# A change to a kernel

A Trainium2 kernel in Tile for eight cores. Each change is traced through the code before it is run; then its result is given, and at the end why.

## The inputs

From the reference program:

~~~python
D_MODEL = 2048
BATCH = 1
SEQ = 256
DEPTH = 1
D_MIX = D_MODEL
D_GMLP = D_MIX // 2
GMLP_GROUPS = 8
GMLP_GROUP_DIM = D_GMLP // GMLP_GROUPS
GMLP_CHUNK = 128
D_MLSTM = D_MIX - D_GMLP
MLSTM_HEADS = 4
MLSTM_HEAD_DIM = D_MLSTM // MLSTM_HEADS
MLSTM_CHUNK = 128
CONV_WIDTH = 4
PEER_HEADS = 8
PEER_N_KEYS = 128
PEER_N_EXPERTS = PEER_N_KEYS * PEER_N_KEYS
PEER_QUERY_DIM = 256
PEER_HALF_DIM = PEER_QUERY_DIM // 2
PEER_TOPK = 16
PEER_TOKEN_BLOCK = 128
N_MOD = 6
EPS = 1e-6
IN_COLS = 2 * D_GMLP + 4 * D_MLSTM + 2 * MLSTM_HEADS
IN_SPLITS = (D_GMLP, 2 * D_GMLP, 2 * D_GMLP + 2 * D_MLSTM,
             2 * D_GMLP + 3 * D_MLSTM, 2 * D_GMLP + 4 * D_MLSTM)
kernel_name = "hybrid_gmlp_mlstm_peer_block"
_drawn_inputs = setup_float32
def setup_float32(seed: int = 0) -> dict:
    key = jax.random.key(0)
    ks = jax.random.split(key, 24)
    nrm = jax.random.normal
    D, H, dh = D_MODEL, MLSTM_HEADS, MLSTM_HEAD_DIM
    b_gates = jnp.concatenate(
        [0.1 * nrm(ks[6], (DEPTH, H)),
         jnp.linspace(3.0, 6.0, H)[None, :] + 0.1 * nrm(ks[7], (DEPTH, H))], axis=-1)
    return {
        "x": nrm(ks[0], (BATCH, SEQ, D)),
        "c": nrm(ks[1], (BATCH, D)),
        "ada_w": nrm(ks[2], (DEPTH, D, N_MOD * D)) * (0.5 * D ** -0.5),
        "ada_b": 0.02 * nrm(ks[3], (DEPTH, N_MOD * D)),
        "norm_mix_g": 1.0 + 0.02 * nrm(ks[4], (DEPTH, D)),
        "w_in": nrm(ks[5], (DEPTH, D, IN_COLS)) * D ** -0.5,
        "b_gates": b_gates,
        "conv_w": nrm(ks[8], (DEPTH, CONV_WIDTH, 2 * D_MLSTM)) * CONV_WIDTH ** -0.5,
        "conv_b": 0.02 * nrm(ks[9], (DEPTH, 2 * D_MLSTM)),
        "gmlp_norm_g": 1.0 + 0.02 * nrm(ks[10], (DEPTH, GMLP_GROUPS, GMLP_GROUP_DIM)),
        "gmlp_w_spatial": nrm(ks[11], (DEPTH, GMLP_GROUPS, GMLP_CHUNK, GMLP_CHUNK)) * (0.5 * GMLP_CHUNK ** -0.5),
        "gmlp_b_spatial": 1.0 + 0.02 * nrm(ks[12], (DEPTH, GMLP_GROUPS, GMLP_CHUNK)),
        "mlstm_norm_g": 1.0 + 0.02 * nrm(ks[13], (DEPTH, H, dh)),
        "w_out": nrm(ks[14], (DEPTH, D_MIX, D)) * D_MIX ** -0.5,
        "norm_ffn_g": 1.0 + 0.02 * nrm(ks[15], (DEPTH, D)),
        "peer_w_query": nrm(ks[16], (DEPTH, D, PEER_HEADS * PEER_QUERY_DIM)) * D ** -0.5,
        "peer_sub_keys_1": nrm(ks[17], (DEPTH, PEER_N_KEYS, PEER_HALF_DIM)) * PEER_HALF_DIM ** -0.5,
        "peer_sub_keys_2": nrm(ks[18], (DEPTH, PEER_N_KEYS, PEER_HALF_DIM)) * PEER_HALF_DIM ** -0.5,
        "peer_expert_down": nrm(ks[19], (DEPTH, PEER_N_EXPERTS, D)) * D ** -0.5,
        "peer_expert_up": nrm(ks[20], (DEPTH, PEER_N_EXPERTS, D)) * PEER_HEADS ** -0.5,
        "final_norm_g": 1.0 + 0.02 * nrm(ks[21], (D,)),
    }
def setup_float32(seed=0):
    import zlib
    import numpy as np
    out = dict(_drawn_inputs(seed))
    spreads = {}
    factors = {'ada_b': 2.924,
     'norm_mix_g': 8.0,
     'conv_b': 200.0,
     'gmlp_norm_g': 64.0,
     'gmlp_b_spatial': 24.904,
     'mlstm_norm_g': 200.0,
     'norm_ffn_g': 50.392,
     'final_norm_g': 7.368,
     'conv_w': 8.0}
    for name, (base, spread) in spreads.items():
        noise = np.random.default_rng([zlib.crc32(name.encode()), seed]).standard_normal(out[name].shape)
        drawn = base * np.exp(spread * noise) if base else spread * noise
        out[name] = __import__('jax').numpy.asarray(drawn.astype(out[name].dtype))
    for name, factor in factors.items():
        out[name] = (out[name] * factor).astype(out[name].dtype)
    return out
def setup_inputs():
    return {k: jnp.asarray(v).astype(jnp.bfloat16) for k, v in setup_float32(0).items()}
~~~

## The kernel

This version passes the check below. Parts that the changes do not touch are left out, as marked.

~~~python
import concourse.bass as bass
from concourse import mybir
F32 = mybir.dt.float32
BF = mybir.dt.bfloat16
U32 = mybir.dt.uint32
A = mybir.AluOpType
AF = mybir.ActivationFunctionType
X = mybir.AxisListType.X
GROUPS = [list(range(8))]
EPS = 1e-6
def input_shard_spec():
    eight = ("core_a", "core_b", "hbm")
# ... lines 13 to 21 left out
def kernel(tc, ins, outs):
# ... lines 23 to 28 left out
    vhd = vp // 2
    ds = bass.ds
# ... lines 31 to 34 left out
    P = persist.__enter__()
# ... lines 36 to 41 left out
    def acc():
        return PS.tile([128, 512], F32, name="acc", tag="acc")
    def tpb():
        return TP.tile([128, 1024], BF, name="tpt", tag="tpt")
    mid_cm = tc.tile_pool(name="mid", bufs=1)
    M = mid_cm.__enter__()
    ph1_cm = tc.tile_pool(name="ph1", bufs=1)
    P1 = ph1_cm.__enter__()
    SYNC = mybir.DependencyInfo(mybir.DependencyClass.Sync, mybir.DependencyReason.DATA)
    chain = []
    def bulk(out, in_, depth=4):
        d = nc.sync.dma_start(out=out, in_=in_)
        if len(chain) >= depth:
            tc.add_manual_dep(d.ins, chain[-depth].ins.name, SYNC, reason="bounded loads in flight")
        chain.append(d)
        return d
    dma = nc.sync.dma_start
    gdma = nc.gpsimd.dma_start
    vec = M.tile([32, 128], BF, name="vec")
    vec2 = M.tile([34, 128], BF, name="vec2")
    nc.scalar.dma_start(out=vec[0:16, :], in_=ins["c"][0].rearrange("(k q) -> k q", q=128))
    nc.scalar.dma_start(out=vec[16:32, :], in_=ins["norm_mix_g"][0].rearrange("(k q) -> k q", q=128))
    nc.scalar.preload_act_table_set("gelu_and_others")
    x_sb = P1.tile([128, 2, 2048], BF, name="x_sb", tag="xh")
    for i in range(2):
        bulk(x_sb[:, i, :], ins["x"][0, i * 128:(i + 1) * 128, :])
    ada_v = ins["ada_w"][0].rearrange("(k p) (j n) -> p k j n", p=128, j=6)
    ada1 = []
    for q in range(4):
        t = STG.tile([128, 4, 2, 256], BF, name="ada", tag="dn")
        for j in range(2):
            bulk(t[:, :, j, :], ada_v[:, 4 * q:4 * q + 4, j, ds(pid * 256, 256)])
        ada1.append(t)
    ones_f = P.tile([128, 128], F32, name="ones_f")
    nc.gpsimd.memset(ones_f[:], 1.0)
    id_f = P.tile([128, 128], F32, name="id_f")
    nc.gpsimd.affine_select(out=id_f[:], in_=ones_f[:], pattern=[[-1, 128]], compare_op=A.is_equal, fill=0.0,
                            base=0, channel_multiplier=1)
    id_b = P.tile([128, 128], BF, name="id_b")
    nc.vector.tensor_copy(id_b[:], id_f[:])
    nhalf = P.tile([128, 2], F32, name="nhalf")
    nc.vector.memset(nhalf[:], -0.5)
# ... lines 84 to 88 left out
    ghd = gpid // 2
    w_in = ins["w_in"][0].rearrange("(k p) n -> p k n", p=128)
    WG8 = P1.tile([128, 16, 8], BF, name="WG8")
    gdma(out=vec2[0:12, :],
         in_=ins["ada_b"][0].rearrange("(j n) -> j n", j=6)[:, ds(gpid * 256, 256)].rearrange("j (h q) -> j h q", q=128))
    gdma(out=vec2[12:28, :],
         in_=ins["conv_w"][0].rearrange("t (a n) -> t a n", a=2)[:, :, ds(ghd * 256, 256)].rearrange(
             "t a (h q) -> t a h q", q=128))
# ... lines 97 to 112 stand in the diff
    bulk(WG8[:], w_in[:, :, 6144:6152])
    wload(WQ, hd * 256 + 2048, 256)
    wload(WK, hd * 256 + 3072, 256)
    wload(WV, hd * 256 + 4096, 256)
    wload(WVG, pid * 128 + 1024, 128)
    wload(WU, pid * 128, 128)
    wload(WO, pid * 128 + 5120, 128)
    ada2 = P.tile([128, 4, 16, 256], BF, name="ada2", tag="dT1")
    wout = P.tile([128, 16, 256], BF, name="wout", tag="wo")
    wqt = P.tile([128, 16, 258], BF, name="wq", tag="wq")
    wq = wqt[:].rearrange("p a b -> p (a b)")[:, 0:4096].rearrange("p (a b) -> p a b", a=16)
    for j in range(4):
        for q in range(4):
            bulk(ada2[:, j, 4 * q:4 * q + 4, :], ada_v[:, 4 * q:4 * q + 4, j + 2, ds(pid * 256, 256)])
        if j == 1:
            for q in range(4):
                bulk(wout[:, 4 * q:4 * q + 4, :],
                     ins["w_out"][0].rearrange("(k p) n -> p k n", p=128)[:, 4 * q:4 * q + 4, :])
    for q in range(4):
        bulk(wq[:, 4 * q:4 * q + 4, :], ins["peer_w_query"][0].rearrange("(k p) n -> p k n", p=128)[:, 4 * q:4 * q + 4, :])
    down_v = ins["peer_expert_down"][0].rearrange("(b p) d -> b p d", p=128)
    up_v = ins["peer_expert_up"][0].rearrange("(b p) d -> p b d", p=128)
    mall = M.tile([128, 8, 4], F32, name="mall")
    yall = P.tile([128, 2, 8, 256], BF, name="yall", tag="ya")
    sfall = P.tile([128, 8, 2], F32, name="sfall")
    xse = P.tile([128, 16, 130], F32, name="xse", tag="xa")
# ... lines 139 to 163 stand in the diff
        nc.gpsimd.tensor_tensor(dst, dst, nhalf[:, 0:dst.shape[1]], A.pow)
    def bcast_cols(cols, name, pool):
        p = acc()
        for i in range(2):
            d = pool.tile([128, 128], F32, name=name + "d%d" % i)
            nc.vector.tensor_scalar_mul(d[:], ones_f[:], cols[:, i:i + 1])
            nc.tensor.matmul(p[:, i * 128:(i + 1) * 128], lhsT=d[:], rhs=id_f[:], start=True, stop=True)
# ... lines 171 to 177 stand in the diff
    gdma(out=x_own[:], in_=ins["x"][0].rearrange("(i p) d -> p i d", p=128)[:, :, ds(gpid * 256, 256)])
    keys = M.tile([128, 2, 128], BF, name="keys")
    gdma(out=keys[:, 0, :], in_=ins["peer_sub_keys_1"][0])
    gdma(out=keys[:, 1, :], in_=ins["peer_sub_keys_2"][0])
    def xgroup(g):
        t = tpb()
        for kk in range(4):
            k = 4 * g + kk
            for i in range(2):
                nc.tensor.transpose(t[:, kk * 256 + i * 128:kk * 256 + (i + 1) * 128],
                                    x_sb[:, i, k * 128:(k + 1) * 128], id_b[:])
        return t
    def xscale(g, t):
        nc.vector.tensor_tensor(xr[:, 4 * g:4 * g + 4, :], t[:].rearrange("p (a b) -> p a b", a=4),
                                rxb[:, None, :].to_broadcast([128, 4, 256]), A.mult)
    t0_ = xgroup(0)
# ... lines 194 to 210 stand in the diff
    nc.vector.tensor_reduce(mod1[:], mp1[:, 0:8].rearrange("p (m z) -> p m z", z=2), X, A.add)
# ... lines 212 to 217 stand in the diff
    gb_bc = M.tile([128, 128], BF, name="gb_bc")
    gdma(out=gb_bc[:], in_=ins["gmlp_b_spatial"][0, 0:1, :].partition_broadcast(128))
    mg_bc = M.tile([128, 128], BF, name="mg_bc")
    mg_flat = ins["mlstm_norm_g"].rearrange("a h d -> a (h d)")
    gdma(out=mg_bc[:], in_=mg_flat[:, ds(gpid * 128, 128)].partition_broadcast(128))
    fg_bc = P.tile([128, 256], BF, name="fg_bc")
    gdma(out=fg_bc[:], in_=ins["final_norm_g"].rearrange("(a n) -> a n", a=1)[:, ds(gpid * 256, 256)].partition_broadcast(128))
# ... lines 225 to 227 left out
                            base=0, channel_multiplier=-1)
    nc.gpsimd.affine_select(out=wsp[:], in_=wsp[:], pattern=[[-1, 128]], compare_op=A.is_ge, fill=0.0, base=0,
                            channel_multiplier=1)
    iota_b = M.tile([128, 128], BF, name="iota_b")
    nc.gpsimd.iota(iota_b[:], pattern=[[1, 128]], base=0, channel_multiplier=0, allow_small_or_imprecise_dtypes=True)
    iota16 = P.tile([128, 16], F32, name="iota16")
# ... lines 234 to 242 stand in the diff
            nc.tensor.transpose(txo[:, j * 256 + i * 128:j * 256 + (i + 1) * 128], x_own[:, i, j * 128:(j + 1) * 128],
                                id_b[:])
    xoT = P.tile([128, 2, 256], F32, name="xoT")
    nc.scalar.copy(xoT[:].rearrange("p a b -> p (a b)"), txo[:, 0:512])
    tk = tpb()
    for j in range(2):
        nc.tensor.transpose(tk[:, j * 128:(j + 1) * 128], keys[:, j, :], id_b[:])
    keysT = P.tile([128, 2, 128], BF, name="keysT")
    nc.scalar.copy(keysT[:].rearrange("p a b -> p (a b)"), tk[:, 0:256])
    am = M.tile([128, 8, 2], F32, name="am")
    nc.vector.tensor_scalar_add(am[:], mall[:, :, 2:4], 1.0)
    nc.vector.tensor_mul(am[:], am[:], vT[:, 16:32].rearrange("p (a b) -> p a b", b=2))
    h = P1.tile([128, 16, 256], BF, name="h", tag="xh")
    for k in range(16):
        c, j = k // 2, k % 2
        if k % 5 in (0, 2, 4):
            nc.vector.tensor_scalar(h[:, k, :], xr[:, k, :], am[:, c, j:j + 1], mall[:, c, j:j + 1], A.mult, A.add)
        else:
            nc.scalar.activation(h[:, k, :], xr[:, k, :], AF.Identity, bias=mall[:, c, j:j + 1],
                                 scale=am[:, c, j:j + 1])
    def projT(dst, W, col):
        for k in range(16):
            nc.tensor.matmul(dst, lhsT=W[:, k, col], rhs=h[:, k, :], start=(k == 0), stop=(k == 15))
    def projN(dst, W, i):
        for k in range(16):
            nc.tensor.matmul(dst, lhsT=h[:, k, i * 128:(i + 1) * 128], rhs=W[:, k, :], start=(k == 0), stop=(k == 15))
    post = P1.tile([128, 4096], F32, name="post", tag="xr")
    used = [0]
    def carve(n, rows=128):
# ... lines 272 to 298 stand in the diff
    def qsrc(m):
        return (pQ if m < 2 else pK)[:, (m % 2) * 256:(m % 2) * 256 + 256]
    def conv_id(m):
        nc.scalar.activation(cva[m], qsrc(m), AF.Identity, bias=wT[:, 28 + m:29 + m], scale=wT[:, 24 + m:25 + m])
    def conv_tap(m):
        for sft in range(1, 4):
            w = wT[:, 12 + 4 * (3 - sft) + m:13 + 4 * (3 - sft) + m]
            nc.vector.scalar_tensor_tensor(cva[m][:, sft:], qsrc(m)[:, 0:256 - sft], w, cva[m][:, sft:], A.mult, A.add)
    conv_id(0)
    conv_id(1)
    nc.vector.scalar_tensor_tensor(lf, frow, 0.0, af, A.min, A.subtract)
    nc.vector.tensor_tensor_scan(Brow, ones_row[:], lf, 0.0, A.mult, A.add)
    nc.vector.tensor_sub(rrow, irow, Brow)
    nc.vector.tensor_tensor_scan(Mrow, rrow, rrow, 0.0, A.max, A.max)
    nc.vector.tensor_add(BM, Brow, Mrow)
    conv_tap(0)
# ... lines 315 to 320 stand in the diff
        nc.tensor.matmul(pM[:, 256 + i:257 + i], lhsT=rrow[:, sl], rhs=ones_row[:, 0:1], start=True, stop=True)
        nc.tensor.matmul(pM[:, 258 + i:259 + i], lhsT=BM[:, sl], rhs=neg_row[:, 0:1], start=True, stop=True)
    nc.tensor.matmul(pM[:, 0:256], lhsT=neg_row[:], rhs=Mrow, start=True, stop=True)
# ... lines 324 to 330 stand in the diff
    nc.scalar.activation(emn[:], rcol[:, 2:4], AF.Exp)
    Wt = M.tile([128, 384], F32, name="Wt")
    nc.vector.scalar_tensor_tensor(Wt[:, 0:256], pM[:, 0:256], rcol[:, 0:1], maskadd[:], A.add, A.add)
    nc.vector.scalar_tensor_tensor(Wt[:, 256:384], pM[:, 128:256], rcol[:, 1:2], maskadd[:, 0:128], A.add, A.add)
    nc.scalar.activation(Wt[:], Wt[:], AF.Exp)
# ... lines 336 to 343 stand in the diff
    pS = acc()
    for dd in range(2):
        nc.tensor.matmul(pS[:, 0:256], lhsT=qk[:, 2 + dd, 0:128], rhs=qk[:, dd, :], start=(dd == 0), stop=(dd == 1))
# ... lines 347 to 362 stand in the diff
    vn = M.tile([128, 2, 128], BF, name="vn")
    for i in range(2):
        nc.vector.scalar_tensor_tensor(vn[:, i, :], vg[:, i, :], ssv[:, i:i + 1], gg_bc[:], A.mult, A.mult)
    tw = tpb()
    nc.tensor.transpose(tw[:, 0:128], wsp[:], id_b[:])
    wspT = M.tile([128, 128], BF, name="wspT")
    nc.scalar.copy(wspT[:], tw[:, 0:128])
    pA = [acc(), acc()]
# ... lines 371 to 382 stand in the diff
    for i in range(2):
# ... lines 384 to 390 stand in the diff
    nc.gpsimd.tensor_tensor(fac[:], fac[:], nhalf[:], A.pow)
    yT = [P.tile([128, 256], BF, name="yT%d" % z) for z in range(2)]
    ygt = M.tile([128, 2, 128], F32, name="ygt")
    nc.vector.tensor_tensor(ygt[:], pm[:, 0:256].rearrange("p (a b) -> p a b", a=2),
# ... lines 395 to 401 stand in the diff
    for i in range(2):
# ... lines 403 to 427 stand in the diff
    af2 = P.tile([128, 2], F32, name="af2")
    nc.vector.tensor_scalar_add(af2[:], mod2[:, 4:6], 1.0)
# ... lines 430 to 453 stand in the diff
    cc_cm.__exit__(None, None, None)
    xb = xse[:].bitcast(BF)
    sfv = sfall[:].rearrange("p a b -> p (a b)")
    nc.vector.tensor_copy(xb[:, :, 0], sfv)
    nc.vector.tensor_sub(xb[:, :, 1], sfv, xb[:, :, 0])
    downT = [P.tile([128, 16, 1024], BF, name="downT%d" % z, tag="dT%d" % z) for z in range(2)]
    up = P2.tile([128, 16, 2048], BF, name="up")
    dns = {}
# ... lines 462 to 468 stand in the diff
            t = tpb()
            for kk in range(8):
                k = hh * 8 + kk
                nc.tensor.transpose(t[:, kk * 128:(kk + 1) * 128], dn[:, k * 128:(k + 1) * 128], id_b[:])
            dstv = downT[b // 8][:, hh * 8:(hh + 1) * 8, (b % 8) * 128:(b % 8 + 1) * 128]
            srcv = t[:].rearrange("p (a b) -> p a b", a=8)
            if engs[hh] == "v":
# ... lines 476 to 494 stand in the diff
    for b in range(4):
        load(b)
    px2 = acc()
    for i in range(2):
        for j in range(2):
            nc.tensor.transpose(px2[:, i * 256 + j * 128:i * 256 + (j + 1) * 128], x2[:, j, i * 128:(i + 1) * 128],
                                id_f[:])
# ... lines 502 to 509 stand in the diff
    pq = [acc(), acc()]
    qT = P2.tile([128, 2, 256], BF, name="qT")
    sqc = P2.tile([128, 2], F32, name="sqc")
    sqb = P2.tile([128, 2, 128], BF, name="sqb")
    for j in range(2):
# ... lines 515 to 530 stand in the diff
        for j in range(2):
            nc.tensor.matmul(ps_[:, j * 128:(j + 1) * 128], lhsT=qT[:, j, i * 128:(i + 1) * 128], rhs=keysT[:, j, :],
                             start=True, stop=True)
        S = P2.tile([128, 2, 128], F32, name="S", tag="S%d" % i)
# ... lines 535 to 540 stand in the diff
    pall = P2.tile([128, 3, 256], BF, name="pall", tag="pl")
    cc_cm = tc.collective(replica_groups=GROUPS, sems=7,
                          shared_outs=[pall[:], rc[:, 0, 0], rc[:, 0, 1], rc[:, 1, 0], rc[:, 1, 1], fa[:, 0], fa[:, 1]])
    cc = cc_cm.__enter__()
    def topk(i):
        S = Ss[i]
        v = P2.tile([128, 2, 16], F32, name="v%d" % i)
# ... lines 548 to 608 stand in the diff
        for i in range(2):
            dst = pp[0][0:16, z * 256 + i * 128:z * 256 + (i + 1) * 128] if z < 2 else pp[1][0:16, i * 128:(i + 1) * 128]
            nc.tensor.transpose(dst, pick[:, i, z * 16:(z + 1) * 16], id_f[:])
    nc.vector.tensor_copy(pmsg[:, 0:2, :].rearrange("p a b -> p (a b)"), pp[0][0:16, :])
    nc.vector.tensor_copy(pmsg[:, 2, :], pp[1][0:16, 0:256])
# ... lines 614 to 625 stand in the diff
        tsl = slice(i * 128, (i + 1) * 128)
        if i == 0:
            oh1s[i] = P2.tile([128, 16, 128], BF, name="oh10")
        else:
            oh1s[i] = P.tile([128, 16, 128], BF, name="oh11", tag="xa")
        oh1 = oh1s[i]
        for e in range(16):
            nc.vector.tensor_scalar(oh1[:, e, :], pall[:, 0, tsl], loc16[:, e:e + 1], None, A.is_equal)
        nc.vector.tensor_tensor(oh1[:], oh1[:], pall[:, 2, None, tsl].to_broadcast([128, 16, 128]), A.mult)
    def second_onehot(i, e0, e1):
        if i not in o2s:
            o2s[i] = P.tile([128, 128, 128], BF, name="oh2%d" % i, tag="dT%d" % i)
        for e in range(e0, e1):
# ... lines 639 to 664 stand in the diff
        if i not in ybs:
            ybs[i] = STG.tile([128, 2, 8, 128], BF, name="ybi", tag="dn")
        py = acc()
        for b in range(16):
            nc.tensor.matmul(py[:].rearrange("p (c q) -> p c q", c=8), lhsT=act[:, b, i * 128:(i + 1) * 128],
                             rhs=up[:, b, :].rearrange("p (c n q) -> p n c q", c=8, n=4)[:, n], start=(b == 0),
                             stop=(b == 15))
        dst = ybs[i][:, n // 2, :, (n % 2) * 64:(n % 2 + 1) * 64]
        if n % 2 == 0 or i == 0:
            nc.scalar.copy(dst, py[:].rearrange("p (c q) -> p c q", c=8))
        else:
            nc.vector.tensor_copy(dst, py[:].rearrange("p (c q) -> p c q", c=8))
# ... lines 677 to 680 left out
    x3s = [P2.tile([128, 256], F32, name="x3%d" % i, tag="S%d" % i) for i in range(2)]
    fss = [P2.tile([128, 2], F32, name="fss%d" % i) for i in range(2)]
    def sum_y(i, hf):
        pr = acc()
        sl = slice(hf * 128, (hf + 1) * 128)
        for r in range(8):
            nc.tensor.matmul(pr[:, 0:128], lhsT=id_b[:], rhs=rc[:, i, hf, r, :], start=(r == 0), stop=(r == 7))
# ... lines 688 to 694 stand in the diff
        nc.vector.tensor_add(fmsg[i][:, 128:129], fss[i][:, 0:1], fss[i][:, 1:2])
        cc.remote_dma_broadcast_einops(fa[:, i], fmsg[i][:], remote_sem=cc.sems[5 + i], repeat="R p f -> S p R f")
        cc.wait_inc(cc.sems[5 + i], 16, acquire=[fa[:, i]])
    def last(i):
        ro = P2.tile([128, 1], F32, name="ro%d" % i)
        nc.vector.tensor_reduce(ro[:], fa[:, i, :, 128], X, A.add)
        rsqrt_mean(ro[:], ro[:], 2048.0)
# ... lines 702 to 722 stand in the diff
    send_x(0)
    second(1, 1)
    send_y(1, 0)
    second(1, 2)
    last(0)
# ... lines 728 to 737 left out
~~~

## The check

Each version is built for the chip and then run in the instruction-level simulator with its race detector on. The run must end, and the outputs must be finite and agree with the reference within bounds. A version can fail by a data race, a semaphore race, a deadlock, NaN or inf, wrong values, a read of memory that it has not written, or a refusal by the build. The simulator fills memory that was never written with NaN and refuses most reads of bytes that still belong to an earlier tile. Tile gives a tile its slot at its first write; tiles of one tag take their slots in the order in which the code first writes them, while other ready work may be reordered; a deadlock over slots is found when the kernel is built.

## Change 1, to the kernel above

~~~diff
--- before.py
+++ after.py
@@ -97,16 +97,15 @@
     gdma(out=vec2[28:32, :],
          in_=ins["conv_b"][0].rearrange("(a n) -> a n", a=2)[:, ds(ghd * 256, 256)].rearrange("a (h q) -> a h q", q=128))
     gdma(out=vec2[32:34, :], in_=ins["norm_ffn_g"][0][ds(gpid * 256, 256)].rearrange("(h q) -> h q", q=128))
-    bgt = M.tile([33, 1], BF, name="bgt")
-    gdma(out=bgt[0:1, :], in_=ins["b_gates"][0:1, ds(ghd, 1)])
-    gdma(out=bgt[32:33, :], in_=ins["b_gates"][0:1, ds(ghd + 4, 1)])
+    bgt = M.tile([1, 2], BF, name="bgt")
+    gdma(out=bgt[:, 0:1], in_=ins["b_gates"][0:1, ds(ghd, 1)])
+    gdma(out=bgt[:, 1:2], in_=ins["b_gates"][0:1, ds(ghd + 4, 1)])
     WQ = P1.tile([128, 16, 256], BF, name="WQ")
     WK = P1.tile([128, 16, 256], BF, name="WK")
     WV = P1.tile([128, 16, 256], BF, name="WV")
     WU = P1.tile([128, 16, 128], BF, name="WU")
     WVG = P1.tile([128, 16, 128], BF, name="WVG")
     WO = P1.tile([128, 16, 128], BF, name="WO")
-    WG = P1.tile([128, 16, 33], BF, name="WG")
     def wload(W, off, n):
         for q in range(4):
             bulk(W[:, 4 * q:4 * q + 4, :], w_in[:, 4 * q:4 * q + 4, ds(off, n)])
@@ -139,25 +138,15 @@
     cc_cm = tc.collective(replica_groups=GROUPS, sems=5,
                           shared_outs=[mall[:], yall[:, 0], yall[:, 1], sfall[:], xse[:, :, 1:130]])
     cc = cc_cm.__enter__()
-    tv = tpb()
-    nc.tensor.transpose(tv[:, 0:32], vec[:], id_b[0:32, 0:32])
-    vT = M.tile([128, 32], F32, name="vT")
-    nc.vector.tensor_copy(vT[:], tv[:, 0:32])
-    cth = M.tile([128, 16], F32, name="cth")
-    nc.scalar.activation(cth[:], vT[:, 0:16], AF.Tanh, scale=0.5)
-    csil = M.tile([128, 16], F32, name="csil")
-    nc.vector.tensor_scalar(csil[:], cth[:], 0.5, 0.5, A.mult, A.add)
-    nc.vector.tensor_mul(csil[:], csil[:], vT[:, 0:16])
-    chl = M.tile([128, 16, 2], BF, name="chl")
-    nc.vector.tensor_copy(chl[:, :, 0], csil[:])
-    nc.vector.tensor_sub(chl[:, :, 1], csil[:], chl[:, :, 0])
     sq_junk = M.tile([128, 256], BF, name="sq_junk")
     xr = P1.tile([128, 16, 256], F32, name="xr", tag="xr")
     xj = xr[:].rearrange("p a b -> p (a b)").bitcast(BF)
-    ssx = M.tile([128, 2], F32, name="ssx")
+    ssx = M.tile([128, 3], F32, name="ssx")
     nc.scalar.activation(xj[:, 0:2048], x_sb[:, 0, :], AF.Square, accum_out=ssx[:, 0:1])
-    nc.vector.scalar_tensor_tensor(xj[:, 2048:4096], x_sb[:, 1, :], 1.0, x_sb[:, 1, :], A.mult, A.mult,
+    nc.vector.scalar_tensor_tensor(xj[:, 2048:3200], x_sb[:, 1, 0:1152], 1.0, x_sb[:, 1, 0:1152], A.mult, A.mult,
                                    accum_out=ssx[:, 1:2])
+    nc.scalar.activation(xj[:, 3200:4096], x_sb[:, 1, 1152:2048], AF.Square, accum_out=ssx[:, 2:3])
+    nc.vector.tensor_add(ssx[:, 1:2], ssx[:, 1:2], ssx[:, 2:3])
     rx = M.tile([128, 2], F32, name="rx")
     def rsqrt_mean(dst, src, n):
         nc.vector.tensor_scalar(dst, src, 1.0 / n, EPS, A.mult, A.add)
@@ -171,7 +160,19 @@
         r = pool.tile([128, 256], F32, name=name)
         nc.vector.tensor_copy(r[:], p[:, 0:256])
         return r
-    rsqrt_mean(rx[:], ssx[:], 2048.0)
+    rsqrt_mean(rx[:], ssx[:, 0:2], 2048.0)
+    tv = tpb()
+    nc.tensor.transpose(tv[:, 0:32], vec[:], id_b[0:32, 0:32])
+    vT = M.tile([128, 32], F32, name="vT")
+    nc.vector.tensor_copy(vT[:], tv[:, 0:32])
+    cth = M.tile([128, 16], F32, name="cth")
+    nc.scalar.activation(cth[:], vT[:, 0:16], AF.Tanh, scale=0.5)
+    csil = M.tile([128, 16], F32, name="csil")
+    nc.vector.tensor_scalar(csil[:], cth[:], 0.5, 0.5, A.mult, A.add)
+    nc.vector.tensor_mul(csil[:], csil[:], vT[:, 0:16])
+    chl = M.tile([128, 16, 2], BF, name="chl")
+    nc.vector.tensor_copy(chl[:, :, 0], csil[:])
+    nc.vector.tensor_sub(chl[:, :, 1], csil[:], chl[:, :, 0])
     wsp = M.tile([128, 128], BF, name="wsp")
     gdma(out=wsp[:], in_=ins["gmlp_w_spatial"][0, 0])
     x_own = M.tile([128, 2, 256], BF, name="x_own")
@@ -194,17 +195,15 @@
     t1_ = xgroup(1)
     rxb = bcast_cols(rx, "rxb", M)
     xscale(0, t0_)
-    t2_ = xgroup(2)
-    xscale(1, t1_)
-    t3_ = xgroup(3)
     mp1 = acc()
     for k in range(16):
         for m in range(4):
             nc.tensor.matmul(mp1[:, 2 * m:2 * m + 2], lhsT=ada1[k // 4][:, k % 4, m // 2, (m % 2) * 128:(m % 2 + 1) * 128],
                              rhs=chl[:, k, :], start=(k == 0 and m == 0), stop=(k == 15), skip_group_check=True)
+    t2_ = xgroup(2)
+    xscale(1, t1_)
     tv2 = tpb()
     nc.tensor.transpose(tv2[:, 0:34], vec2[:], id_b[0:34, 0:34])
-    xscale(2, t2_)
     wT = M.tile([128, 34], F32, name="wT")
     nc.vector.tensor_copy(wT[:], tv2[:, 0:34])
     mod1 = M.tile([128, 4], F32, name="mod1")
@@ -212,6 +211,8 @@
     nc.vector.tensor_add(mod1[:], mod1[:], wT[:, 0:4])
     cc.remote_dma_broadcast_einops(mall[:], mod1[:], remote_sem=cc.sems[0], repeat="R p f -> S p R f")
     cc.wait_inc(cc.sems[0], 16, acquire=[mall[:]])
+    xscale(2, t2_)
+    t3_ = xgroup(3)
     xscale(3, t3_)
     gg_bc = M.tile([128, 128], BF, name="gg_bc")
     gdma(out=gg_bc[:], in_=ins["gmlp_norm_g"][0, 0:1, :].partition_broadcast(128))
@@ -234,9 +235,6 @@
     nc.gpsimd.iota(iota16[:], pattern=[[1, 16]], base=0, channel_multiplier=0, allow_small_or_imprecise_dtypes=True)
     loc16 = P.tile([128, 16], BF, name="loc16")
     gdma(out=loc16[:], in_=iota_b[:, ds(gpid * 16, 16)])
-    nc.vector.memset(WG[:], 0.0)
-    nc.vector.tensor_copy(WG[:, :, 0:1], WG8[:, :, ds(vhd, 1)])
-    nc.vector.tensor_copy(WG[:, :, 32:33], WG8[:, :, ds(vhd + 4, 1)])
     txo = tpb()
     for j in range(2):
         for i in range(2):
@@ -272,27 +270,37 @@
         r = post[0:rows, used[0]:used[0] + n]
         used[0] += n
         return r
-    pG = acc()
-    projT(pG[0:33, 0:256], WG, slice(0, 33))
     pQ = acc()
     projT(pQ[:, 0:256], WQ, slice(0, 128))
+    pG = acc()
+    for i in range(2):
+        for k in range(16):
+            nc.tensor.matmul(pG[:, i * 8:(i + 1) * 8], lhsT=h[:, k, i * 128:(i + 1) * 128], rhs=WG8[:, k, :],
+                             start=(k == 0), stop=(k == 15))
+    g4 = M.tile([128, 4], F32, name="g4")
+    nc.vector.tensor_copy(g4[:].rearrange("p (a b) -> p a b", b=1),
+                          pG[:, 0:16].rearrange("p (a b) -> p a b", b=4)[:, :, ds(vhd, 1)])
     projT(pQ[:, 256:512], WQ, slice(128, 256))
+    pR = acc()
+    for i in range(2):
+        for z in range(2):
+            nc.tensor.matmul(pR[0:1, z * 256 + i * 128:z * 256 + (i + 1) * 128], lhsT=g4[:, 2 * i + z:2 * i + z + 1],
+                             rhs=id_f[:], start=True, stop=True)
     pK = acc()
     projT(pK[:, 0:256], WK, slice(0, 128))
     projT(pK[:, 256:512], WK, slice(128, 256))
     pV = acc()
     projN(pV[:, 0:256], WV, 0)
     projN(pV[:, 256:512], WV, 1)
-    bgf = M.tile([33, 1], F32, name="bgf")
-    nc.vector.tensor_copy(bgf[0:1, :], bgt[0:1, :])
-    nc.vector.tensor_copy(bgf[32:33, :], bgt[32:33, :])
+    bgf = M.tile([1, 2], F32, name="bgf")
+    nc.vector.tensor_copy(bgf[:], bgt[:])
     irow, frow, af, lf, Brow, rrow, Mrow, BM = [carve(256, 1) for _ in range(8)]
-    nc.vector.tensor_scalar_add(frow, pG[32:33, 0:256], bgf[32:33, :])
+    nc.vector.tensor_scalar_add(frow, pR[0:1, 256:512], bgf[:, 1:2])
     nc.vector.scalar_tensor_tensor(af, frow, -1.0, frow, A.mult, A.max)
     nc.scalar.preload_act_table_set("natural_log_exp_and_others")
     nc.scalar.activation(af, af, AF.Exp, scale=-1.0)
     nc.scalar.activation(af, af, AF.Ln, bias=1.0)
-    nc.vector.tensor_scalar_add(irow, pG[0:1, 0:256], bgf[0:1, :])
+    nc.vector.tensor_scalar_add(irow, pR[0:1, 0:256], bgf[:, 0:1])
     qk = M.tile([128, 4, 256], BF, name="qk")
     cva = [carve(256) for _ in range(4)]
     thb = [carve(256) for _ in range(2)]
@@ -315,6 +323,10 @@
     conv_tap(1)
     conv_id(2)
     conv_id(3)
+    vm = M.tile([128, 2, 257], BF, name="vm")
+    nc.vector.memset(vm[:, :, 256:257], 1.0)
+    for i in range(2):
+        nc.scalar.copy(vm[:, i, 0:256], pV[:, i * 256:(i + 1) * 256])
     pM = acc()
     for i in range(2):
         sl = slice(i * 128, (i + 1) * 128)
@@ -324,7 +336,9 @@
     pU = acc()
     projN(pU[:, 256:384], WVG, 0)
     projN(pU[:, 384:512], WVG, 1)
-    projT(pU[:, 0:256], WU, slice(0, 128))
+    pO = acc()
+    projN(pO[:, 0:128], WO, 0)
+    projN(pO[:, 128:256], WO, 1)
     rcol = M.tile([128, 4], F32, name="rcol")
     nc.vector.tensor_copy(rcol[:], pM[:, 256:260])
     emn = M.tile([128, 2], F32, name="emn")
@@ -336,8 +350,6 @@
     nc.scalar.preload_act_table_set("gelu_and_others")
     conv_tap(2)
     conv_tap(3)
-    vm = M.tile([128, 2, 257], BF, name="vm")
-    nc.vector.memset(vm[:, :, 256:257], 1.0)
     for m in range(4):
         nc.scalar.activation(thb[m % 2], cva[m], AF.Tanh, scale=0.5)
         nc.vector.scalar_tensor_tensor(qk[:, m, :], thb[m % 2], 1.0, cva[m], A.add, A.mult)
@@ -347,16 +359,18 @@
     for dd in range(2):
         nc.tensor.matmul(pS[:, 256:384], lhsT=qk[:, 2 + dd, 128:256], rhs=qk[:, dd, 128:256], start=(dd == 0),
                          stop=(dd == 1))
+    projT(pU[:, 0:256], WU, slice(0, 128))
     vg = M.tile([128, 2, 128], F32, name="vg")
     so = M.tile([128, 2, 128], F32, name="so")
     ssv = M.tile([128, 2], F32, name="ssv")
+    nc.scalar.activation(so[:].rearrange("p a b -> p (a b)"), pO[:, 0:256], AF.Tanh, scale=0.5)
     for i in range(2):
         nc.scalar.activation(vg[:, i, :], pU[:, 256 + i * 128:384 + i * 128], AF.Gelu)
         nc.scalar.activation(sq_junk[:, 0:128], vg[:, i, :], AF.Square, accum_out=ssv[:, i:i + 1])
-        nc.vector.tensor_copy(vm[:, i, 0:256], pV[:, i * 256:(i + 1) * 256])
     Pt = M.tile([128, 3, 128], BF, name="Pt")
     nc.vector.scalar_tensor_tensor(Pt[:].rearrange("p a b -> p (a b)"), pS[:, 0:384], 1.0 / 64.0,
                                    Wt[:], A.mult, A.mult)
+    nc.vector.scalar_tensor_tensor(so[:], so[:], 1.0, mg_bc[:, None, :].to_broadcast([128, 2, 128]), A.add, A.mult)
     uT = M.tile([128, 256], F32, name="uT")
     nc.scalar.activation(uT[:], pU[:, 0:256], AF.Gelu)
     rsqrt_mean(ssv[:], ssv[:], 128.0)
@@ -371,12 +385,19 @@
     nc.tensor.matmul(pA[0][:, 0:257], lhsT=Pt[:, 0, :], rhs=vm[:, 0, :], start=True, stop=True)
     nc.tensor.matmul(pA[1][:, 0:257], lhsT=Pt[:, 1, :], rhs=vm[:, 0, :], start=True, stop=False)
     nc.tensor.matmul(pA[1][:, 0:257], lhsT=Pt[:, 2, :], rhs=vm[:, 1, :], start=False, stop=True)
-    pO = acc()
-    projN(pO[:, 0:128], WO, 0)
-    projN(pO[:, 128:256], WO, 1)
     pm = acc()
     for i in range(2):
         nc.tensor.matmul(pm[:, i * 128:(i + 1) * 128], lhsT=vn[:, i, :], rhs=wspT[:], start=True, stop=True)
+    mp2 = acc()
+    def mod2_matmul(j):
+        for k in range(16):
+            for hh in range(2):
+                m = 2 * j + hh
+                nc.tensor.matmul(mp2[:, 2 * m:2 * m + 2], lhsT=ada2[:, j, k, hh * 128:(hh + 1) * 128],
+                                 rhs=chl[:, k, :], start=(j == 0 and k == 0 and hh == 0), stop=(k == 15),
+                                 skip_group_check=True)
+    mod2_matmul(0)
+    mod2_matmul(1)
     ssn = M.tile([128, 2], F32, name="ssn")
     den = M.tile([128, 2], F32, name="den")
     fac = M.tile([128, 2], F32, name="fac")
@@ -384,7 +405,6 @@
         s1 = slice(i, i + 1)
         nc.scalar.activation(den[:, s1], pA[i][:, 256:257], AF.Abs)
         nc.scalar.activation(sq_junk[:, 0:256], pA[i][:, 0:256], AF.Square, accum_out=ssn[:, s1])
-    nc.scalar.activation(so[:].rearrange("p a b -> p (a b)"), pO[:, 0:256], AF.Tanh, scale=0.5)
     nc.vector.tensor_tensor(den[:], den[:], emn[:], A.max)
     nc.vector.scalar_tensor_tensor(den[:], den[:], EPS, den[:], A.mult, A.mult)
     nc.vector.scalar_tensor_tensor(fac[:], ssn[:], 1.0 / 256.0, den[:], A.mult, A.add)
@@ -395,7 +415,6 @@
                             gb_bc[:, None, :].to_broadcast([128, 2, 128]), A.add)
     nc.vector.tensor_mul(yT[0][:], ygt[:].rearrange("p a b -> p (a b)"), uT[:])
     cc.remote_dma_broadcast_einops(yall[:, 0], yT[0][:], remote_sem=cc.sems[1], repeat="R p f -> S p R f")
-    nc.vector.scalar_tensor_tensor(so[:], so[:], 1.0, mg_bc[:, None, :].to_broadcast([128, 2, 128]), A.add, A.mult)
     nc.vector.tensor_scalar_mul(fac[:], fac[:], 0.5)
     ym = M.tile([128, 2, 128], BF, name="ym")
     ty = tpb()
@@ -403,25 +422,19 @@
         s1 = slice(i, i + 1)
         nc.vector.scalar_tensor_tensor(ym[:, i, :], pA[i][:, ds(vhalf * 128, 128)], fac[:, s1], so[:, i, :], A.mult, A.mult)
         nc.tensor.transpose(ty[:, i * 128:(i + 1) * 128], ym[:, i, :], id_b[:])
-    nc.vector.tensor_copy(yT[1][:], ty[:, 0:256])
+    y1_ready = nc.vector.tensor_copy(yT[1][:], ty[:, 0:256])
     cc.remote_dma_broadcast_einops(yall[:, 1], yT[1][:], remote_sem=cc.sems[2], repeat="R p f -> S p R f")
     for z in range(2):
         cc.wait_inc(cc.sems[1 + z], 16, acquire=[yall[:, z]])
-    mp2 = acc()
-    for j in range(4):
-        for k in range(16):
-            for hh in range(2):
-                m = 2 * j + hh
-                nc.tensor.matmul(mp2[:, 2 * m:2 * m + 2], lhsT=ada2[:, j, k, hh * 128:(hh + 1) * 128],
-                                 rhs=chl[:, k, :], start=(j == 0 and k == 0 and hh == 0), stop=(k == 15),
-                                 skip_group_check=True)
-        if j == 1:
-            px = [acc(), acc()]
-            for z in range(2):
-                for jj in range(2):
-                    for kk in range(8):
-                        nc.tensor.matmul(px[jj][:, 0:256], lhsT=wout[:, z * 8 + kk, jj * 128:(jj + 1) * 128],
-                                         rhs=yall[:, z, kk, :], start=(z == 0 and kk == 0), stop=(z == 1 and kk == 7))
+    mod2_matmul(2)
+    px = [acc(), acc()]
+    def outproj(z):
+        for jj in range(2):
+            for kk in range(8):
+                nc.tensor.matmul(px[jj][:, 0:256], lhsT=wout[:, z * 8 + kk, jj * 128:(jj + 1) * 128],
+                                 rhs=yall[:, z, kk, :], start=(z == 0 and kk == 0), stop=(z == 1 and kk == 7))
+    outproj(0)
+    mod2_matmul(3)
     mod2 = P.tile([128, 8], F32, name="mod2")
     nc.vector.tensor_reduce(mod2[:], mp2[:, 0:16].rearrange("p (m z) -> p m z", z=2), X, A.add)
     nc.vector.tensor_add(mod2[:], mod2[:], wT[:, 4:12])
@@ -430,24 +443,28 @@
     nc.vector.tensor_mul(af2[:], af2[:], wT[:, 32:34])
     cc.remote_dma_broadcast_einops(sfall[:], mod2[:, 2:4], remote_sem=cc.sems[3], repeat="R p f -> S p R f")
     cc.wait_inc(cc.sems[3], 16, acquire=[sfall[:]])
+    outproj(1)
     for cm in (ph1_cm, mid_cm):
         cm.__exit__(None, None, None)
     ph2_cm = tc.tile_pool(name="ph2", bufs=1, reuse_waits="tile")
     P2 = ph2_cm.__enter__()
     x2 = xoT
-    x2sq = P2.tile([128, 2, 256], F32, name="x2sq", tag="x2sq")
+    x2sq = P2.tile([128, 2, 256], BF, name="x2sq")
+    ones_c = P2.tile([128, 1], BF, name="ones_c")
+    nc.vector.memset(ones_c[:], 1.0)
     msg = P2.tile([128, 2, 129], F32, name="msg", tag="pl")
     pss = acc()
     for j in range(2):
         nc.vector.scalar_tensor_tensor(x2[:, j, :], px[j][:, 0:256], mod2[:, j:j + 1], xoT[:, j, :],
                                        A.mult, A.add)
         nc.scalar.activation(x2sq[:, j, :], x2[:, j, :], AF.Square)
-        nc.vector.tensor_scalar_mul(msg[:, j, 0:128].bitcast(BF), x2[:, j, :], af2[:, j:j + 1])
+    nc.scalar.activation(msg[:, 0, 0:128].bitcast(BF), x2[:, 0, :], AF.Identity, scale=af2[:, 0:1])
+    nc.vector.tensor_scalar_mul(msg[:, 1, 0:128].bitcast(BF), x2[:, 1, :], af2[:, 1:2])
     for i in range(2):
         for j in range(2):
-            nc.tensor.matmul(pss[:, i:i + 1], lhsT=x2sq[:, j, i * 128:(i + 1) * 128], rhs=ones_f[:, 0:1],
+            nc.tensor.matmul(pss[:, i:i + 1], lhsT=x2sq[:, j, i * 128:(i + 1) * 128], rhs=ones_c[:],
                              start=(j == 0), stop=(j == 1))
-    nc.vector.tensor_copy(msg[:, :, 128], pss[:, 0:2])
+    x_ready = nc.vector.tensor_copy(msg[:, :, 128], pss[:, 0:2])
     cc.remote_dma_broadcast_einops(xse[:, :, 1:130], msg[:], remote_sem=cc.sems[4],
                                    repeat="R p j f -> S p (R j) f")
     cc.wait_inc(cc.sems[4], 16, acquire=[xse[:, :, 1:130]])
@@ -462,7 +479,13 @@
     def load(b):
         dns[b] = STG.tile([128, 2048], BF, name="dn", tag="dn")
         for z in range(2):
-            bulk(dns[b][:, z * 1024:(z + 1) * 1024], down_v[b][:, z * 1024:(z + 1) * 1024], 3)
+            d = bulk(dns[b][:, z * 1024:(z + 1) * 1024], down_v[b][:, z * 1024:(z + 1) * 1024], 3)
+            if (b, z) == (0, 0):
+                tc.add_manual_dep(d.ins, y1_ready.ins.name, SYNC, reason="behind the exchange")
+            if (b, z) == (4, 0):
+                tc.add_manual_dep(d.ins, x_ready.ins.name, SYNC, reason="behind the exchange")
+    def load_up(q):
+        bulk(up[:, q, :], up_v[:, q, :], 3)
     def tr(b, engs):
         dn = dns[b]
         for hh in range(2):
@@ -476,19 +499,25 @@
                 nc.vector.tensor_copy(dstv, srcv)
             else:
                 nc.scalar.copy(dstv, srcv)
+        if 3 < b:
+            load_up(b - 4)
         if b + 4 < 16:
             load(b + 4)
-        if b == 11:
-            for q in range(16):
-                bulk(up[:, q, :], up_v[:, q, :], 2)
+        if b == 15:
+            for q in range(12, 16):
+                load_up(q)
     gel = P.tile([128, 16, 256], BF, name="gel", tag="ya")
-    pre = P2.tile([128, 2, 256], F32, name="pre", tag="x2sq")
+    pre = P2.tile([128, 2, 256], F32, name="pre")
     bE = P2.tile([128, 16], F32, name="bE")
+    pes = {}
     def fp(b):
         pe_ = acc()
         for k in range(16):
             nc.tensor.matmul(pe_[:, 0:258], lhsT=downT[b // 8][:, k, (b % 8) * 128:(b % 8 + 1) * 128], rhs=xb[:, k, 0:258],
                              start=(k == 0), stop=(k == 15))
+        pes[b] = pe_
+    def fe(b):
+        pe_ = pes[b]
         nc.vector.tensor_reduce(bE[:, b:b + 1], pe_[:, 0:2], X, A.add)
         nc.vector.tensor_tensor(pre[:, b % 2, :], pe_[:, 2:258], rfb[:], A.mult)
         nc.scalar.activation(gel[:, b, :], pre[:, b % 2, :], AF.Gelu, bias=bE[:, b:b + 1])
@@ -502,8 +531,8 @@
     x2t = P2.tile([128, 2, 256], F32, name="x2t")
     nc.scalar.copy(x2t[:].rearrange("p a b -> p (a b)"), px2[:])
     gfb = bcast_cols(mod2[:, 6:8], "gfb", P2)
-    tr(0, "va")
-    tr(1, "va")
+    for b in range(4):
+        tr(b, "va")
     rf = P2.tile([128, 2], F32, name="rf")
     nc.vector.tensor_reduce(rf[:], xse[:, :, 129].rearrange("p (r j) -> p j r", j=2), X, A.add)
     rsqrt_mean(rf[:], rf[:], 2048.0)
@@ -515,16 +544,15 @@
         for k in range(16):
             nc.tensor.matmul(pq[j][:, 0:258], lhsT=wq[:, k, j * 128:(j + 1) * 128], rhs=xb[:, k, 0:258],
                              start=(k == 0), stop=(k == 15))
+        nc.vector.tensor_copy(qT[:, j, :], pq[j][:, 2:258])
         nc.vector.tensor_reduce(sqc[:, j:j + 1], pq[j][:, 0:2], X, A.add)
         nc.vector.tensor_scalar_mul(sqb[:, j, :], ones_f[:], sqc[:, j:j + 1])
-        nc.vector.tensor_copy(qT[:, j, :], pq[j][:, 2:258])
-    rfb = bcast_cols(rf, "rfb", P2)
-    tr(2, "aa")
+    tr(4, "aa")
     pk = acc()
     for j in range(2):
         nc.tensor.matmul(pk[:, j * 128:(j + 1) * 128], lhsT=sqb[:, j, :], rhs=keysT[:, j, :], start=True, stop=True)
     sqk = P2.tile([128, 256], F32, name="sqk")
-    nc.vector.tensor_copy(sqk[:], pk[:, 0:256])
+    nc.scalar.copy(sqk[:], pk[:, 0:256])
     Ss = []
     for i in range(2):
         ps_ = acc()
@@ -535,6 +563,7 @@
         nc.vector.scalar_tensor_tensor(S[:].rearrange("p a b -> p (a b)"), ps_[:, 0:256], rf[:, i:i + 1], sqk[:],
                                        A.mult, A.add)
         Ss.append(S)
+    rfb = bcast_cols(rf, "rfb", P2)
     pick = P2.tile([128, 2, 48], F32, name="pick")
     rc = P.tile([128, 2, 2, 8, 128], BF, name="rc", tag="wo")
     fa = P.tile([128, 2, 8, 129], F32, name="fa", tag="wq")
@@ -548,61 +577,81 @@
         ix = P2.tile([128, 2, 16], U32, name="ix%d" % i)
         for j in range(2):
             nc.vector.max(v[:, j, 0:8], S[:, j, :])
+            yield
             nc.vector.max_index(ix[:, j, 0:8], v[:, j, 0:8], S[:, j, :])
+            yield
             nc.vector.match_replace(S[:, j, :], v[:, j, 0:8], S[:, j, :], -3e38)
+            yield
             nc.vector.max(v[:, j, 8:16], S[:, j, :])
+            yield
             nc.vector.max_index(ix[:, j, 8:16], v[:, j, 8:16], S[:, j, :])
+            yield
         ixf = P2.tile([128, 2, 16], F32, name="ixf%d" % i)
         nc.gpsimd.tensor_copy(ixf[:], ix[:])
-        cand = P2.tile([128, 16, 16], F32, name="cand", tag="cand")
+        cand = P2.tile([128, 16, 16], F32, name="cand%d" % i)
         nc.vector.tensor_tensor(cand[:], v[:, 0, :, None].to_broadcast([128, 16, 16]),
                                 v[:, 1, None, :].to_broadcast([128, 16, 16]), A.add)
+        yield
         cf = cand[:].rearrange("p a b -> p (a b)")
         tv_ = P2.tile([128, 16], F32, name="tv%d" % i)
         tpos = P2.tile([128, 16], U32, name="tpos%d" % i)
-        yield
         nc.vector.max(tv_[:, 0:8], cf)
+        yield
         nc.vector.max_index(tpos[:, 0:8], tv_[:, 0:8], cf)
+        yield
         nc.vector.match_replace(cf, tv_[:, 0:8], cf, -3e38)
+        yield
         nc.vector.max(tv_[:, 8:16], cf)
+        yield
         nc.vector.max_index(tpos[:, 8:16], tv_[:, 8:16], cf)
+        yield
         ngm = P2.tile([128, 1], F32, name="ngm%d" % i)
         nc.vector.tensor_scalar_mul(ngm[:], tv_[:, 0:1], -0.5)
+        yield
         ex = P2.tile([128, 16], F32, name="ex%d" % i)
         nc.scalar.activation(ex[:], tv_[:], AF.Tanh, bias=ngm[:], scale=0.5)
         ab = P2.tile([128, 2, 16], U32, name="ab%d" % i)
         nc.vector.tensor_single_scalar(ab[:, 0, :], tpos[:], 4, A.logical_shift_right)
+        yield
         nc.vector.tensor_single_scalar(ab[:, 1, :], tpos[:], 15, A.bitwise_and)
+        yield
         abf = P2.tile([128, 2, 16], F32, name="abf%d" % i)
         nc.vector.tensor_copy(abf[:], ab[:])
-        eq = P2.tile([128, 2, 16, 16], F32, name="eq", tag="eq")
+        yield
+        eq = P2.tile([128, 2, 16, 16], BF, name="eq%d" % i)
         nc.vector.tensor_tensor(eq[:], abf[:, :, :, None].to_broadcast([128, 2, 16, 16]),
                                 iota16[:, None, None, :].to_broadcast([128, 2, 16, 16]), A.is_equal)
+        yield
         nc.vector.tensor_tensor(eq[:], eq[:], ixf[:, :, None, :].to_broadcast([128, 2, 16, 16]), A.mult)
+        yield
         nc.vector.tensor_reduce(pick[:, i, 0:32].rearrange("p (a b) -> p a b", a=2), eq[:], X, A.add)
+        yield
         exd = P2.tile([128, 16], F32, name="exd%d" % i)
         nc.vector.tensor_scalar(exd[:], ex[:], -1.0, 1.0, A.mult, A.add)
+        yield
         nc.vector.reciprocal(exd[:], exd[:])
+        yield
         gs = P2.tile([128, 1], F32, name="gs%d" % i)
         nc.vector.scalar_tensor_tensor(ex[:], ex[:], 1.0, exd[:], A.add, A.mult, accum_out=gs[:])
+        yield
         nc.vector.reciprocal(gs[:], gs[:])
+        yield
         nc.vector.tensor_scalar_mul(pick[:, i, 32:48], ex[:], gs[:])
         yield
     tops = [topk(0), topk(1)]
-    next(tops[0])
-    fp(0)
-    tr(3, "aa")
-    next(tops[0])
-    fp(1)
-    tr(4, "aa")
-    next(tops[1])
-    fp(2)
-    tr(5, "aa")
-    next(tops[1])
-    fp(3)
-    tr(6, "aa")
-    fp(4)
-    tr(7, "aa")
+    def pump(n):
+        for _ in range(n):
+            for g in tops:
+                next(g, None)
+    for b in range(3):
+        fp(b)
+        tr(b + 5, "aa")
+        pump(6)
+    for b in range(3, 6):
+        fe(b - 3)
+        fp(b)
+        pump(100 if b == 5 else 6)
+        tr(b + 5, "aa")
     pp = [acc(), acc()]
     pmsg = P2.tile([16, 3, 256], BF, name="pmsg")
     for z in range(3):
@@ -614,12 +663,15 @@
     cc.remote_dma_broadcast_einops(pall[:].rearrange("p a b -> p (a b)"), pmsg[:].rearrange("p a b -> p (a b)"),
                                    remote_sem=cc.sems[0], repeat="R p f -> S (R p) f")
     cc.wait_inc(cc.sems[0], 16, acquire=[pall[:]])
-    fp(5)
-    tr(8, "av")
+    fe(3)
+    fe(4)
     fp(6)
-    tr(9, "av")
+    fe(5)
+    tr(11, "aa")
     fp(7)
-    tr(10, "av")
+    fe(6)
+    tr(12, "aa")
+    fe(7)
     oh1s = {}
     o2s = {}
     def first_onehot(i):
@@ -639,26 +691,34 @@
             eng = nc.gpsimd if e % 6 == 5 else nc.vector
             eng.tensor_scalar(o2s[i][:, e, :], pall[:, 1, i * 128:(i + 1) * 128], float(e), None, A.is_equal)
     act = gel
+    pgs = {}
     def gates(i, ch):
         pg = acc()
         for tt in range(32):
             t = ch * 32 + tt
             nc.tensor.matmul(pg[:, tt * 16:(tt + 1) * 16], lhsT=o2s[i][:, :, t], rhs=oh1s[i][:, :, t], start=True,
                              stop=True)
+        pgs[i, ch] = pg
+    def mask(i, ch, b0, b1):
         t0 = i * 128 + ch * 32
-        nc.vector.tensor_tensor(act[:, :, t0:t0 + 32], pg[:].rearrange("p (t i) -> p i t", i=16),
-                                gel[:, :, t0:t0 + 32], A.mult)
+        nc.vector.tensor_tensor(act[:, b0:b1, t0:t0 + 32],
+                                pgs[i, ch][:].rearrange("p (t i) -> p i t", i=16)[:, b0:b1, :],
+                                gel[:, b0:b1, t0:t0 + 32], A.mult)
     first_onehot(0)
-    fp(8)
-    tr(11, "aa")
-    fp(9)
-    tr(12, "aa")
-    cut = [0, 20, 40, 60, 80, 104, 128]
-    for n, b in enumerate(range(10, 16)):
-        second_onehot(0, cut[n], cut[n + 1])
+    cuts = [0, 32, 64, 96, 128]
+    for b in range(8, 12):
         fp(b)
-        if b + 3 < 16:
-            tr(b + 3, "aa")
+        second_onehot(0, cuts[b - 8], cuts[b - 7])
+        fe(b)
+        if b < 11:
+            tr(b + 5, "aa")
+    for ch in range(4):
+        fp(12 + ch)
+        gates(0, ch)
+        fe(12 + ch)
+        mask(0, ch, 0, 12)
+    for ch in range(4):
+        mask(0, ch, 12, 16)
     fmsg = [P2.tile([128, 129], F32, name="fmsg%d" % i) for i in range(2)]
     ybs, pys = {}, {}
     def second(i, n):
@@ -688,7 +748,7 @@
         x3 = x3s[i]
         nc.vector.tensor_tensor(x3[:, sl], pr[:, 0:128], gfb[:, sl], A.mult)
         nc.vector.tensor_add(x3[:, sl], x3[:, sl], x2t[:, i, sl])
-        x3j = P2.tile([128, 256], F32, name="x3j", tag="cand")
+        x3j = P2.tile([128, 256], F32, name="x3j", tag="pl")
         nc.scalar.activation(x3j[:, sl], x3[:, sl], AF.Square, accum_out=fss[i][:, hf:hf + 1])
         nc.vector.tensor_mul(fmsg[i][:, hf * 64:(hf + 1) * 64].bitcast(BF), x3[:, sl], fg_bc[:, sl])
     def send_x(i):
@@ -702,21 +762,24 @@
         ob = STG.tile([128, 8, 256], BF, name="ob", tag="dn")
         nc.vector.tensor_scalar_mul(ob[:], fa[:, i, :, 0:128].bitcast(BF), ro[:])
         dma(out=out[0].rearrange("(i p) d -> i p d", p=128)[i], in_=ob[:].rearrange("p a b -> p (a b)"))
-    for ch in range(4):
-        gates(0, ch)
     first_onehot(1)
-    second_onehot(1, 0, 32)
+    second_onehot(1, 0, 40)
     second(0, 0)
-    second_onehot(1, 32, 64)
+    second_onehot(1, 40, 80)
     second(0, 1)
     send_y(0, 0)
-    second_onehot(1, 64, 96)
+    second_onehot(1, 80, 128)
     second(0, 2)
-    second_onehot(1, 96, 128)
-    for ch in range(4):
-        gates(1, ch)
+    gates(1, 0)
+    gates(1, 1)
     second(0, 3)
+    mask(1, 0, 0, 16)
+    mask(1, 1, 0, 16)
     send_y(0, 1)
+    gates(1, 2)
+    gates(1, 3)
+    mask(1, 2, 0, 16)
+    mask(1, 3, 0, 16)
     second(1, 0)
     sum_y(0, 0)
     sum_y(0, 1)
~~~

### Trace

1. Hunks in order.
 - Gate biases: `bgt` becomes [1,2]; `WG` goes.
 - The `vT`/`csil`/`chl` block moves below `rsqrt_mean`; the second square sum splits at column 1152, with `ssx` [128,3].
 - `xgroup`/`xscale`/`mp1` are reordered over tags acc and tpt.
 - Gates: `pG` is token-major, `g4` selects columns, `pR` transposes them.
 - `vm` is filled earlier by ScalarE; `pO` moves up; `projT(pU[:, 0:256]...)` moves down.
 - `mod2_matmul(j)` and `outproj(z)` split the old loop.
 - `x2sq` turns BF with `ones_c`; `pre`, `cand%d`, `eq%d` get own slots.
 - Loads gain two manual edges; `load_up` is spread over `tr`.
 - `fp` splits into `fp`/`fe`, `gates` into `gates`/`mask`; top-k becomes interleaved generators.
 - `x3j` moves to tag "pl".

2. Square sum. ScalarE fills `xj[:, 0:2048]`, VectorE 2048:3200 (1152 columns), ScalarE 3200:4096 (896 columns). 1152 + 896 = 2048, and `xj` has 8192 BF elements. `ssx[:, 2:3]` is written by its `accum_out` before `tensor_add` reads it. `rsqrt_mean(rx[:], ssx[:, 0:2], 2048.0)` gives shape 2, matching `nhalf`. Correct.

3. Do gate columns select the right values? `WG8` holds columns 6144 to 6151: four input gates, then four forget gates. `pG` column is 8i + 4z + head. With b=4, a = 2i + z, and `ds(vhd, 1)` takes the head. So `g4` column 2i+z holds gate z of token block i. Then `lhsT=g4[:, 2 * i + z...]` against `id_f` gives a [1,128] row at z*256 + i*128. First trip (0,0): 0:128; last (1,1): 384:512. `irow` reads 0:256 and `frow` 256:512, with biases `bgf[:, 0:1]` and `bgf[:, 1:2]`, loaded at `ghd` and `ghd + 4`. Both operands are F32. Each `start=True` clears bits over the bank, but each `pR` group is one matmul, and `pG` group i=0 finishes before i=1 starts. No data is cleared, as the Trainium skill states for PSUM. The meaning is kept.

4. Transposes. Order in tpt is tv, t0_, t1_, t2_, tv2, t3_. With only two slots, t2_ needs t0_ released by `xscale(0, t0_)`, which precedes it; tv2 needs t1_ released by `xscale(1, t1_)`; t3_ follows `xscale(2, t2_)`. `chl` is written before `mp1`. `h` takes `x_sb`'s slot after group 3. No cycle.

5. Acc slots in the mLSTM part: pQ, pG, pR, pK, pV, pM, pU, pO, pS, pA0, pA1, pm, mp2, px0, px1. The ring length is left out. `pG` leaves after `g4`, `pR` after `irow`, `pV` after the two `vm` copies, `pM` after `Wt`. None of these readers needs a later acc tile. Of pA0, pA1, pm, mp2, px0, px1, if fewer than six slots exist, `pm` leaves with `ygt` and pA with `ym`, independent of px. `pO` is read by Tanh before `so` is scaled, and `so` before `ym`.

6. `mp2` accumulation. `start` is true only for j=0, k=0, hh=0; later columns find clear bits and overwrite. The matmuls interposed (`px`, `ty`) lie in other banks. All j = 0, 1, 2, 3 are called once, before `mod2`. For `px[jj]`, `outproj(0)` starts at kk=0 and `outproj(1)` stops at kk=7: 16 terms each. `yall` waits precede both. `outproj(1)` stands before the first read of `px`.

7. Statistics. `x2sq` and `ones_c` are both BF, so matmul dtypes agree; sums stay in F32 PSUM. The squares' rounding averages over 2048 terms. `ones_c` is memset first. ScalarE's `scale=af2[:, 0:1]` is a legal pointer operand, and `af2` is written earlier.

8. Manual edges. `load(0)` waits on `y1_ready`, `load(4)` on `x_ready`; both are VectorE copies created earlier in code, and neither depends on expert loads. Later bulk loads depend on chain[-3] only. `load(b+4)` needs `tr(b)` done. `load_up(b-4)` covers 0 to 11 for b=4 to 15, then 12 to 15 at b=15. All sixteen `up` blocks are written before `second`.

9. Loop trips. `tr` runs 0–3, 4, 5–7, 8–10, 11, 12, then 13, 14, 15 at b=8, 9, 10. `fp(0)` follows `tr(0)`, `fp(8)` follows `tr(8)`, `fp(15)` follows `tr(15)`. `fe(0)` comes after `rfb` exists. Pending tiles peak at pe3, pe4, pe5, pp0, pp1: five; `fe(3)` does not read pp. `fe` covers 0–2, 3, 4, 5, 6, 7, 8–11, 12–15, each once.

10. Top-k. `pump(6)` five times and then 100 exhausts both generators before `pick` is transposed. Private `cand%d` and `eq%d` keep the halves apart. `eq` in BF holds 0, 1 or an index up to 127, exact in BF; the reduce writes F32.

11. Does an in-place mask read unwritten `gel`? `mask(0, ch, 0, 12)` touches blocks 0–11, done by `fe(11)`. `mask(0, ch, 12, 16)` runs after `fe(15)`. `fe(13)` writes block 13 only, outside the early masks, so nothing masked is overwritten. pg0–pg3 are held together; pe15 leaves with `fe(15)`, so four slots suffice. `o2s[0]` takes dT0 after `fp(7)`; `o2s[1]` takes dT1 after `fp(15)`. `mask(1, ...)` for all four chunks precedes `second(1, 0)`.

12. `x3j` takes pall's slot. `cc.wait_inc(cc.sems[0], 16, acquire=[pall[:]])` closes the peers' writes; the last local reads are in `second_onehot(1, 80, 128)`, ahead of `sum_y(0, 0)`. Size: 1024 bytes against 1536. Whether the open collective holds pall longer is not shown in the printed lines.

13. Space in the second phase grows: x2sq/pre 2048 to 3072, cand 1024 to 2048, eq 2048 to 2048, `ones_c` 32 padded: 2080 bytes. Printed persistent tiles come to about 104128 bytes and ph2 to about 94304. The staging ring count is left out: four slots of 4096 would give 214816, above about 208 KiB; three would give 210720. The total cannot be formed, so this stays an open risk rather than a finding.

14. Weighing: arithmetic, group flags, slot order and coverage all close. The riskiest new access is `x3j` over pall, closed against peers by the `cc.wait_inc` on sems[0] with `acquire=[pall[:]]`. The strongest remaining doubt is space, which would show as a refusal at build. The forecast is a pass, with that doubt priced in.

Verdict before the run: it passes the check (chance of passing: 64 in 100).

### Result

The version was refused by the build.

~~~text
ValueError: Not enough space for pool "ph2" with 92.09375 kb per partition, max_allocated=0 in MemoryType.SB. There was 90.15625 kb per partition left
Pool allocated at kernel.py:515
~~~

## Trying a fix

The message says that "ph2" wants 92.09375 KB per partition where 90.15625 KB is left: 1984 bytes too many. Step 13 listed the growth but left it open. Before, `x2sq` and `pre` shared 2048 bytes; now they take 1024 + 2048, `cand%d` takes 2048 for 1024, and `ones_c` adds 32 padded. The BF `eq` pair keeps the old 2048. The growth is 2080 bytes, so the old pool, 90.0625 KB, had 96 to spare. The split of `cand` and of `pre` set it off. A repair must free 1984 bytes without tying the interleaved top-k halves together. `x2sq` dies at `pss` before `cand0` is written, and `sqk` dies at the second `S` before `cand1`; each pair matches in size.

~~~diff
--- before.py
+++ after.py
@@ -450,5 +450,5 @@
     P2 = ph2_cm.__enter__()
     x2 = xoT
-    x2sq = P2.tile([128, 2, 256], BF, name="x2sq")
+    x2sq = P2.tile([128, 2, 256], BF, name="x2sq", tag="cd0")
     ones_c = P2.tile([128, 1], BF, name="ones_c")
     nc.vector.memset(ones_c[:], 1.0)
@@ -552,5 +552,5 @@
     for j in range(2):
         nc.tensor.matmul(pk[:, j * 128:(j + 1) * 128], lhsT=sqb[:, j, :], rhs=keysT[:, j, :], start=True, stop=True)
-    sqk = P2.tile([128, 256], F32, name="sqk")
+    sqk = P2.tile([128, 256], F32, name="sqk", tag="cd1")
     nc.scalar.copy(sqk[:], pk[:, 0:256])
     Ss = []
@@ -589,5 +589,5 @@
         ixf = P2.tile([128, 2, 16], F32, name="ixf%d" % i)
         nc.gpsimd.tensor_copy(ixf[:], ix[:])
-        cand = P2.tile([128, 16, 16], F32, name="cand%d" % i)
+        cand = P2.tile([128, 16, 16], F32, name="cand%d" % i, tag="cd%d" % i)
         nc.vector.tensor_tensor(cand[:], v[:, 0, :, None].to_broadcast([128, 16, 16]),
                                 v[:, 1, None, :].to_broadcast([128, 16, 16]), A.add)
~~~

Two slots of 1024 bytes go, so "ph2" asks for 90.09375 KB against 90.15625 KB, with 64 bytes spare. Each `cand` depends through its scores on the last reader of the tile it replaces, so the slot wait adds no cycle, and the two halves stay separate. What remains is what the refusal hid: `x3j` over `pall`, the accumulator ring and the new manual edges. The trace found those sound, though on partly unseen lines, so a pass is likelier than not. Chance of passing: 73 in 100.

The patched version passed the check.

The run confirms that the pool now fits and that nothing hidden behind the refusal fails the check; the patched version was not run on a chip. The patch cures the fault and keeps private `cand` slots. It gives up no overlap, since the data already order both pairs. `qT` could have replaced `sqk`: equally large, last read for the second `S`. "The trace found those sound" overstates: step 12 left the collective's hold on `pall` open.

## Why change 1 failed

The rule comes from the pool declaration: with `bufs=1`, each tag takes a slot as large as its largest tile, and the slots together must fit in what the other pools leave. Within one pool, and without `offset=`, tiles whose lives never meet still cost separate slots unless they share a tag. Before the change, the shared tags "x2sq" and "cand" kept the sum within the room, if that room was the same.

On a chip. The build refuses this version, so no program exists and nothing reaches a chip.

The trace in hindsight. Step 13 went wrong in its conclusion. Its figures hold: growth 2080, persistent tiles 104128, and "ph2 to about 94304", which is exactly what the build counted. It also had the total for four staging slots, 214816, which is about 2,000 over the usable room of about 212,800, yet it ended "The total cannot be formed" and step 14 forecast a pass.

It set three slots beside four without weighing which was the likelier. Printed code pointed to four: `for q in range(4)` fills four "dn" tiles for `ada1` before `mp1`, and `for b in range(4): load(b)` starts four loads before the first `tr`, then `load(b + 4)`. Depth four does not prove four slots, but it makes them likely, and the room reported agrees: 212992 less 104128 and 16384 is 92480, 160 above the 92320 bytes left. The shortage was thus the likelier reading. The doubts that steps 5 and 12 left open, over the accumulator ring and over `pall`, did not fail the patched version.

To carry over. When a change gives tiles their own slots in an already full pool, add up the whole pool and the room left in bytes, and take the staging ring's likely depth from how many tiles the code loads ahead.
